# A change to a kernel

A Trainium2 kernel in raw Bass. Each change is traced through the code before it is run; then its result is given, and at the end why.

## The inputs

From the reference program:

~~~python
D_MODEL = 1024
BATCH = 1
SEQ = 128
DEPTH = 1
DEC_BATCH = 1
DEC_SEQ = 512
PAST_LEN = 128
GRID_W = 64
N_DIFF_HEADS = 4
DIFF_HEAD_DIM = 64
ATT_WIDTH = N_DIFF_HEADS * 2 * DIFF_HEAD_DIM
N_FOURIER_GROUPS = 4
FOURIER_GROUP_DIM = 128
FOURIER_WIDTH = N_FOURIER_GROUPS * FOURIER_GROUP_DIM
MIX_WIDTH = ATT_WIDTH + FOURIER_WIDTH
IN_WIDTH = 3 * ATT_WIDTH + FOURIER_WIDTH
ROPE_BASE = 10000.0
Q_BLOCK = 128
N_PEER_HEADS = 8
PEER_KEY_DIM = 256
N_KEYS = 128
N_EXPERTS = N_KEYS * N_KEYS
PEER_TOPK = 16
TOKEN_BLOCK = 128
EPS = 1e-6
kernel_name = "hybrid_diffattn_fnet_peer_dit_step"
_drawn_inputs = setup_inputs
def setup_inputs(seed: int = 0) -> dict:
    key = jax.random.key(seed)
    ks = jax.random.split(key, 24)
    f32 = jnp.float32
    nrm = lambda k, shp, sc: jax.random.normal(k, shp, f32) * sc
    D = D_MODEL
    cshape = (DEC_BATCH, DEPTH, PAST_LEN, N_DIFF_HEADS, 2 * DIFF_HEAD_DIM)
    return {
        "x_prompt": nrm(ks[0], (BATCH, SEQ, D), 1.0),
        "x_sample": nrm(ks[1], (DEC_BATCH, DEC_SEQ, D), 1.0),
        "cache_k": nrm(ks[2], cshape, 1.0),
        "cache_v": nrm(ks[3], cshape, 1.0),
        "c": nrm(ks[4], (DEC_BATCH, D), 1.0),
        "c_ctx": nrm(ks[5], (D,), 1.0),
        "w_mod": nrm(ks[6], (DEPTH, D, 6 * D), D ** -0.5),
        "b_mod": nrm(ks[7], (DEPTH, 6 * D), 0.01),
        "norm1_g": 1.0 + nrm(ks[8], (DEPTH, D), 0.05),
        "w_in": nrm(ks[9], (DEPTH, D, IN_WIDTH), D ** -0.5),
        "lam_q1": nrm(ks[10], (DEPTH, DIFF_HEAD_DIM), 0.1),
        "lam_k1": nrm(ks[11], (DEPTH, DIFF_HEAD_DIM), 0.1),
        "lam_q2": nrm(ks[12], (DEPTH, DIFF_HEAD_DIM), 0.1),
        "lam_k2": nrm(ks[13], (DEPTH, DIFF_HEAD_DIM), 0.1),
        "subln_g": 1.0 + nrm(ks[14], (DEPTH, 2 * DIFF_HEAD_DIM), 0.05),
        "w_fourier": nrm(ks[15], (DEPTH, N_FOURIER_GROUPS, FOURIER_GROUP_DIM, FOURIER_GROUP_DIM), FOURIER_GROUP_DIM ** -0.5),
        "w_out": nrm(ks[16], (DEPTH, MIX_WIDTH, D), MIX_WIDTH ** -0.5),
        "norm2_g": 1.0 + nrm(ks[17], (DEPTH, D), 0.05),
        "w_query": nrm(ks[18], (DEPTH, D, N_PEER_HEADS * PEER_KEY_DIM), D ** -0.5),
        "sub_keys": nrm(ks[19], (DEPTH, N_PEER_HEADS, 2, N_KEYS, PEER_KEY_DIM // 2), (PEER_KEY_DIM // 2) ** -0.5),
        "expert_u": nrm(ks[20], (DEPTH, N_EXPERTS, D), D ** -0.5),
        "expert_v": nrm(ks[21], (DEPTH, N_EXPERTS, D), 0.5),
        "final_g": 1.0 + nrm(ks[22], (D,), 0.05),
    }
def setup_inputs(seed=0):
    import zlib
    import numpy as np
    out = dict(_drawn_inputs(seed))
    spreads = {}
    factors = {'lam_q1': 5.712}
    for name, (base, spread) in spreads.items():
        noise = np.random.default_rng([zlib.crc32(name.encode()), seed]).standard_normal(out[name].shape)
        drawn = base * np.exp(spread * noise) if base else spread * noise
        out[name] = __import__('jax').numpy.asarray(drawn.astype(out[name].dtype))
    for name, factor in factors.items():
        out[name] = (out[name] * factor).astype(out[name].dtype)
    return out
~~~

## The kernel

This version passes the check below. Parts that the changes do not touch are left out, as marked.

~~~python
import math
from contextlib import ExitStack
import numpy as np
import concourse.bass as bass
from concourse import mybir
ds = bass.ds
P = 128
D = 1024
KD = D // P
NBLK = 5
NSMP = 4
H = 4
DH = 64
NC = 512
HC = NC // 2
MOD_CH = 12
IN_CH = 4
OUT_CH = 2
KEYS_S = 640
PH = 8
# ... lines 21 to 23 left out
SLOTS = PH * TOPK
LAM_INIT = 0.8 - 0.6 * math.exp(-0.3 * 0)
EPS = 1e-6
NEG = -3.0e38
WRING = 3
NB1 = NKEY
# ... lines 30 to 41 stand in the diff
LR, RR1 = 4, 4
def _phase1_jobs():
    jobs = [(("mod", j), "act") for j in range(MOD_CH)]
# ... lines 45 to 55 left out
    for i, u in enumerate(units):
        jobs += [(("fcos",) + u, "act"), (("fsin",) + u, "dve")]
        if i:
# ... lines 59 to 79 stand in the diff
        self.pos = {name: n for n, (name, _) in enumerate(jobs)}
        self.who = [w for _, w in jobs]
        self.nbanks = nbanks
        self.total = len(jobs)
    def emptied(self, n):
        return self.who[n], sum(w == self.who[n] for w in self.who[:n + 1])
    def count(self, who):
        return sum(w == who for w in self.who)
def program(nc, xall, condT, w_mod, b_mod, norm1_g, w_in, lam4, subln_g, w_fourier, w_out, norm2_g,
# ... lines 89 to 92 left out
    B1, B2 = Banks(_phase1_jobs(), 8), Banks(_phase2_jobs(), 4)
    ctx = ExitStack()
    with ctx:
        def sb(name, shape, dt=f32):
            return ctx.enter_context(nc.sbuf_tensor(name, shape, dt))
        def sem(name):
            return ctx.enter_context(nc.semaphore(name))
        ident = sb("ident", [P, P])
        ones = sb("ones", [1, 32])
        lam = sb("lam", [P, 8])
# ... lines 103 to 108 stand in the diff
        ss4 = sb("ss4", [P, 2, H])
        iota = sb("iota", [P, NKEY])
        places = sb("places", [P, TOPK], bf16)
        idx = sb("idx", [P, 2, SLOTS], u32)
        idxn = sb("idxn", [P, 2, RR], u32)
        gates = sb("gates", [P, 2, SLOTS])
        dots = sb("dots", [P, 2, SLOTS])
        sel = sb("sel", [P, 2, SLOTS])
        gsum = sb("gsum", [P, 2, PH])
        rhs_more = sb("rhs_more", [P, QUAD, NKEY])
        XO, G2O, MO, BO, WO, CO = 0, 5120, 7168, 13312, 18432, 35840
# ... lines 120 to 123 left out
        def cutout(lo, n, rows=slice(0, P)):
            return arena[rows, lo:lo + n] if lo < WO else arena_w[rows, lo - WO:lo - WO + n]
        X = cutout(XO, 5120).rearrange("p (b d) -> p b d", b=NBLK)
# ... lines 127 to 134 left out
        H1 = cutout(WO + WRING * KD * NC, 5120).rearrange("p (b d) -> p b d", b=NBLK)
        H2 = [cutout(BO, D)] + [cutout(WO + (MOD_CH + IN_CH) % WRING * KD * NC + b * D, D) for b in range(NSMP)]
        mixT = cutout(WO + WRING * KD * NC, 5120).rearrange("p (k t) -> p k t", k=KD)
# ... lines 138 to 144 stand in the diff
        keys = cutout(BO + 3072, 2048).rearrange("p (g n) -> p g n", g=16)
        gbuf = cutout(WO, NKEY * P).rearrange("p (i t) -> p i t", i=NKEY)
# ... lines 147 to 155 left out
        top = cutout(XO + 2816, 128).rearrange("p (h j) -> p h j", h=PH)
# ... lines 157 to 162 left out
        selT = cutout(XO + 3584, 512).rearrange("p (r w t) -> p r w t", r=2, w=2)
        sel1 = cutout(XO + 4096, 128).bitcast(bf16).rearrange("p (r n) -> p r n", r=2)
        best = cutout(XO + 4352, 256).rearrange("p (h w j) -> p h w j", h=PH, w=2)
        besti = cutout(XO + 4608, 256).bitcast(u32).rearrange("p (h w j) -> p h w j", h=PH, w=2)
        pos = cutout(XO + 4864, 128).bitcast(u32).rearrange("p (h j) -> p h j", h=PH)
# ... lines 168 to 174 stand in the diff
        C_hi, C_lo = sb("C_hi", [P, 2, TD], f32r), sb("C_lo", [P, 2, TD], f32r)
        act_t = sb("act_t", [P, 2, TD])
        rows_late = sb("rows_late", [P, 2, D])
        gap = sb("gap", [P, CO - WO - 4096 - 2048 - 8 * TD - 2 * D])
        hT_hi, hT_lo = sb("hT_hi", [P, KD, TD], f32r), sb("hT_lo", [P, KD, TD], f32r)
# ... lines 180 to 206 left out
        x1_d = nc.dram_tensor("x1_scratch", (NBLK * P, D), f32, kind="Internal").ap()
        gates_d = nc.dram_tensor("gates_scratch", (NB1, P, TD), f32, kind="Internal").ap()
        h2_d = nc.dram_tensor("h2_scratch", (P, D), f32, kind="Internal").ap()
        ps = ctx.enter_context(nc.psum_tensor("ps", [P, 8, NC], f32))
# ... lines 211 to 214 left out
        s_chunk_used = sem("s_chunk_used")
        s_xr = [sem(f"s_xr{b}") for b in range(NBLK)]
        s_out = sem("s_out")
        s_set = sem("s_set"); s_exps = sem("s_exps"); s_sil = sem("s_sil")
        s_lamsum = sem("s_lamsum"); s_lamexp = sem("s_lamexp"); s_lam = sem("s_lam")
        s_fill1 = sem("s_fill1"); s_act1 = sem("s_act1"); s_dve1 = sem("s_dve1")
        s_rows = sem("s_rows"); s_bc = sem("s_bc")
        s_sq1 = sem("s_sq1"); s_var1 = sem("s_var1"); s_rstd1 = sem("s_rstd1"); s_h1 = sem("s_h1"); s_mod2 = sem("s_mod2")
        s_scores = sem("s_scores"); s_amax = sem("s_amax"); s_exp = sem("s_exp"); s_w = sem("s_w")
        s_wT = sem("s_wT"); s_wTc = sem("s_wTc"); s_pv = sem("s_pv"); s_praw = sem("s_praw"); s_asq = sem("s_asq"); s_avar = sem("s_avar")
        s_arstd = sem("s_arstd"); s_att = sem("s_att"); s_attT = sem("s_attT"); s_mix = sem("s_mix")
        s_fill2 = sem("s_fill2"); s_act2 = sem("s_act2"); s_dve2 = sem("s_dve2")
# ... lines 227 to 234 stand in the diff
        s_vin = [sem(f"s_vin{i}") for i in range(2)]
        s_gin = [sem(f"s_gin{i}") for i in range(2)]
        s_uhi = sem("s_uhi"); s_ulo = sem("s_ulo"); s_vhi = sem("s_vhi"); s_vlo = sem("s_vlo")
        s_a = sem("s_a"); s_ge = sem("s_ge"); s_c = sem("s_c"); s_chi = sem("s_chi"); s_clo = sem("s_clo")
        s_v = sem("s_v"); s_h2out = sem("s_h2out"); s_h2in = sem("s_h2in")
        s_row = [sem(f"s_row{i}") for i in range(RR)]
        s_used = sem("s_used"); s_gelu = sem("s_gelu"); s_coef = sem("s_coef")
        s_x2 = sem("s_x2"); s_sq3 = sem("s_sq3"); s_var3 = sem("s_var3"); s_rstd3 = sem("s_rstd3"); s_y = sem("s_y")
        s_step = sem("s_step"); s_setp = sem("s_setp")
        DFT_C = MOD_CH + IN_CH
# ... lines 245 to 253 left out
        UNITS = [(b, h) for b in range(NBLK) for h in range(H)]
        block = ctx.enter_context(nc.Block())
        @block.sync
        def _(sp):
            for i in range(CHUNKS):
# ... lines 259 to 262 left out
                if i < MOD_CH:
                    src = w_mod_v[:, :, i * NC:(i + 1) * NC]
                elif i < DFT_C:
                    c = [IN_COL[x] for x in ("k", "q", "v", "f")][i - MOD_CH]
                    src = w_in_v[:, :, c * NC:(c + 1) * NC]
                elif i == DFT_C:
                    src = dft_seq_d
                else:
                    c = i - OUT_C
                    src = w_out_v[:, :, c * NC:(c + 1) * NC]
                sp.dma_start(chunk[:, i % WRING], src).then_inc(s_chunk[i % WRING], 16)
                if i == DFT_C - 1:
# ... lines 275 to 283 stand in the diff
            sp.dma_start(wq7, w_query_v[:, 7, :]).then_inc(s_wq7, 16)
# ... lines 285 to 291 stand in the diff
            def load_v(n, r):
                sp.dma_start(V_in[:, r], expert_v[ds(n * P, P), :] if not isinstance(n, int)
                             else expert_v[n * P:(n + 1) * P, :]).then_inc(s_vin[r], 16)
            def load_gates(n, j):
                sp.dma_start(gate_in[:, j], gates_d[ds(n, 1)].rearrange("a p t -> (a p) t") if not isinstance(n, int)
                             else gates_d[n]).then_inc(s_gin[j], 16)
# ... lines 298 to 311 stand in the diff
                load_v(j, j)
                load_gates(j, j)
            sp.wait_ge(s_acc0, 1)
            sp.wait_ge(s_h2out, 16)
            sp.dma_start(H2s, h2_d).then_inc(s_h2in, 16)
            sp.wait_ge(s_hTlo, 1)
            sp.wait_ge(s_gev, QUADS * NDEN)
# ... lines 319 to 346 left out
        def _(pool):
# ... lines 348 to 351 left out
            def spread_mod(j):
                pool.wait_ge(s_rows, j + 1)
                part, half = j // 2, j % 2
                for q in range(4):
                    c = q % 2
                    cols = slice(half * NC + q // 2 * HC, half * NC + (q // 2 + 1) * HC)
# ... lines 358 to 377 left out
            def stage_rows(k, i, g, count):
                at = (2 * i + g) * RR
                src = idx[:, k, at:at + RR] if isinstance(i, int) else idx[:, k, ds(at, RR)]
# ... lines 381 to 411 left out
        def _(act):
# ... lines 413 to 434 left out
            for j in range(MOD_CH):
                src = bank1("mod", j)
# ... lines 437 to 450 left out
            for b in range(NBLK):
                for half in range(2):
                    src = bank1("hT", b, half).rearrange("p (k t) -> p k t", k=4)
# ... lines 454 to 480 left out
            def mix_out(u):
                s, g = u
                src = bank1("fmix", s, g)
# ... lines 484 to 487 left out
            for i, u in enumerate(units):
                w = NC if u[0] else P
                src = bank1("fcos", *u)
# ... lines 491 to 496 left out
            def exps(i):
                b, h = UNITS[i]
                for m in range(2):
# ... lines 500 to 505 left out
                    act.activation(dst, ps[:, 2 * m:2 * m + z_, 0:n_], ACT.Exp, bias=amax[:, i % 2, m:m + 1],
                                   accum_out=asum[:, i % 2, m:m + 1]).then_inc(s_exp, 1)
# ... lines 508 to 517 left out
            def att_squares(b):
# ... lines 519 to 523 left out
                for h in range(H):
                    ins = act.activation(squares[:, h * P:(h + 1) * P], att[:, h * P:(h + 1) * P], ACT.Square,
                                         accum_out=ss4[:, 0, h:h + 1])
# ... lines 527 to 533 left out
            for i in range(len(UNITS) + 3):
                if i + 1 < len(UNITS):
                    exps(i + 1)
                if i < len(UNITS):
                    weights_out(i)
                if i % H == 0 and i:
# ... lines 540 to 557 stand in the diff
                    act.wait_ge(s_gq, q - LR + 1)
                act.activation(lhs1[q % LR], ps[:, 6 + q % 2, :].rearrange("p (t n) -> p t n", t=QUAD),
                               ACT.Square).then_inc(s_dsq, 1)
                act.wait_ge(s_dsq, q + 1)
                act.activation(lhs1[q % LR], lhs1[q % LR], ACT.Relu, bias=1.0, scale=-1.0).then_inc(s_lhs1, 1)
            def dense_gates(b, p):
                q = (b - 1) * QUADS + p
                act.wait_ge(s_gq, q + 1)
                act.copy(gbuf[:, :, p * QUAD:(p + 1) * QUAD],
                         ps[:, 4 + q % 2, :].rearrange("p (t n) -> p n t", t=QUAD)).then_inc(s_gev, 1)
                if p + LR - 1 < QUADS:
                    one_hot(q + LR - 1)
# ... lines 570 to 597 stand in the diff
                        act.wait_ge(s_h2out, 16)
                    if bd:
                        dense_gates(bd, p)
            def split_u(n, r, k):
                act.wait_ge(s_uin[r], 16 * k)
                act.copy(U_hi[:, r], U_in[:, r]).then_inc(s_uhi, 1)
# ... lines 604 to 608 left out
            def experts(i, first, last):
                for j in range(2):
# ... lines 611 to 614 left out
                    act.activation(act_t[:, j], ps[:, j, 0:TD], ACT.Gelu).then_inc(s_ge, 1)
# ... lines 616 to 618 left out
                    act.copy(C_hi[:, j], act_t[:, j]).then_inc(s_chi, 1)
                    if not (last and j):
                        split_v(n + 1, 1 - j, i + 1 + j, first and j == 0)
            def dots_gelu(k):
                act.wait_ge(s_used, (k + 1) * SLOTS)
# ... lines 624 to 629 stand in the diff
                experts(i, False, False)
            dots_gelu(0)
# ... lines 632 to 642 left out
        def _(dve):
            steps = [0]
            def link(ins):
                steps[0] += 1
                ins.then_inc(s_step, 1)
                dve.wait_ge(s_step, steps[0])
# ... lines 649 to 685 left out
            def rope(c, b, count):
# ... lines 687 to 701 left out
                for w in range(2):
                    sw = sin[:, :, w, :].unsqueeze(1).broadcast_to([P, 8, 2, 16])
                    ins = dve.tensor_tensor(t1[:, :, :, w, :], zu[:, :, :, 1 - w, :], sw, ALU.mult)
# ... lines 705 to 718 left out
            for i, u in enumerate(units):
                w = NC if u[0] else P
                src = bank1("fsin", *u)
# ... lines 722 to 761 left out
                    att_norm(i // H - 1)
            def bank2(*name):
# ... lines 764 to 789 stand in the diff
                return steps[0]
# ... lines 791 to 795 left out
            def key_tops(b, g, bd=0, share=(0, 0, 0)):
                bank = bank2("score", b, g).rearrange("p (h w n) -> p h w n", h=2, w=2)
                chains = [(hh, w) for hh in range(2) for w in range(2)]
                done = [note(dve.max(best[:, 2 * g + hh, w, 0:8], bank[:, hh, w, :])) for hh, w in chains]
                gate_quads(bd, share[0])
                for c, (hh, w) in enumerate(chains):
                    h = 2 * g + hh
                    dve.wait_ge(s_step, done[c])
                    dve.max_index(besti[:, h, w, 0:8], best[:, h, w, 0:8], bank[:, hh, w, :])
                    ins = dve.match_replace(rest[hh][:, w, :], best[:, h, w, 0:8], bank[:, hh, w, :], NEG)
                    done[c] = note(ins)
                gate_quads(bd, share[1])
                for c, (hh, w) in enumerate(chains):
                    dve.wait_ge(s_step, done[c])
                    done[c] = note(dve.max(best[:, 2 * g + hh, w, 8:16], rest[hh][:, w, :]))
                gate_quads(bd, share[2])
                for c, (hh, w) in enumerate(chains):
                    h = 2 * g + hh
                    dve.wait_ge(s_step, done[c])
                    ins = dve.max_index(besti[:, h, w, 8:16], best[:, h, w, 8:16], rest[hh][:, w, :])
                    if c == 3:
                        ins.then_inc(s_dve2, 1)
            def pair_tops(g, bd=0, share=(0, 0, 0)):
                hs = slice(2 * g, 2 * g + 2)
                dve.tensor_tensor(cand[:, :, 0:16], best[:, hs, 0, 0:1].broadcast_to([P, 2, 16]),
                                  best[:, hs, 1, :], ALU.add)
                dve.tensor_tensor(cand[:, :, 72:80], best[:, hs, 0, 8:16],
                                  best[:, hs, 1, 0:1].broadcast_to([P, 2, 8]), ALU.add)
                sums = note(dve.tensor_tensor(cand[:, :, 16:72].rearrange("p h (i j) -> p h i j", i=7),
                                              best[:, hs, 0, 1:8].unsqueeze(3).broadcast_to([P, 2, 7, 8]),
                                              best[:, hs, 1, 0:8].unsqueeze(2).broadcast_to([P, 2, 7, 8]), ALU.add))
                done = [sums, sums]
                gate_quads(bd, share[0])
                for hh in range(2):
                    dve.wait_ge(s_step, done[hh])
                    done[hh] = note(dve.max(top[:, 2 * g + hh, 0:8], cand[:, hh, :]))
                gate_quads(bd, share[1])
                for hh in range(2):
                    h = 2 * g + hh
                    dve.wait_ge(s_step, done[hh])
                    dve.max_index(pos[:, h, 0:8], top[:, h, 0:8], cand[:, hh, :])
                    done[hh] = note(dve.match_replace(cand2[hh], top[:, h, 0:8], cand[:, hh, :], NEG))
                gate_quads(bd, share[2])
                for hh in range(2):
                    dve.wait_ge(s_step, done[hh])
                    done[hh] = note(dve.max(top[:, 2 * g + hh, 8:16], cand2[hh]))
                for hh in range(2):
                    h = 2 * g + hh
                    dve.wait_ge(s_step, done[hh])
                    done[hh] = note(dve.max_index(pos[:, h, 8:16], top[:, h, 8:16], cand2[hh]))
            def select(n, bd=0, share=(0, 0, 0, 0)):
                b = ORDER[n]
                link(dve.tensor_copy(gsum[:, 1, :], top[:, :, 0]))
                dve.tensor_tensor(top[:, :, :], top[:, :, :],
                                  gsum[:, 1, :].unsqueeze(2).broadcast_to([P, PH, TOPK]),
                                  ALU.subtract).then_inc(s_top, 1)
                link(dve.tensor_copy(idxf.rearrange("p h w j -> p (h w j)"), besti[:, :, :, :].rearrange("p h w j -> p (h w j)")))
                dve.tensor_scalar(posb[:, :, :], pos[:, :, :], 3, None, ALU.logical_shift_right)
                link(dve.tensor_scalar(pos[:, :, :], pos[:, :, :], 7, None, ALU.bitwise_and))
                link(dve.scalar_tensor_tensor(out=far, in0=flat(posb), scalar=9.0, in1=flat(pos),
                                              op0=ALU.is_equal, op1=ALU.mult))
                dve.tensor_scalar(rowf, flat(posb), -1.0, 0.0, ALU.add, ALU.max)
                dve.tensor_scalar(colf, flat(posb), 1.0, 8.0, ALU.is_equal, ALU.mult)
# ... lines 859 to 866 stand in the diff
                                           places[:, :].unsqueeze(1).broadcast_to([P, SLOTS, TOPK]), ALU.is_equal))
                    o4 = onehot.rearrange("p (h s) j -> p h s j", h=PH)
                    eqs = note(dve.tensor_tensor(o4, o4, idxf[:, :, w, :].unsqueeze(2).broadcast_to([P, PH, TOPK, TOPK]), ALU.mult))
# ... lines 870 to 876 stand in the diff
            def gate_weights(n):
                b = ORDER[n]
                dve.wait_ge(s_gexp, n + 1)
                link(dve.tensor_reduce(gsum[:, 0, :], top[:, :, :], AX.X, ALU.add))
                link(dve.reciprocal(gsum[:, 0, :], gsum[:, 0, :]))
                dve.tensor_tensor(gates[:, min(b, 1), :].rearrange("p (h j) -> p h j", h=PH), top[:, :, :],
                                  gsum[:, 0, :].unsqueeze(2).broadcast_to([P, PH, TOPK]), ALU.mult).then_inc(s_gate, 1)
            def gate_rows(b, p):
                if p == 0:
                    dve.wait_ge(s_selT, b)
# ... lines 887 to 893 left out
                ins.then_inc(s_rhs1, 1)
            def ranking(n, b, bd, keys_share, pairs_share, select_share):
                for g in range(4):
                    key_tops(b, g, bd, keys_share if g else (0,) + keys_share[1:])
                    dve.wait_ge(s_step, steps[0])
# ... lines 899 to 924 stand in the diff
                    dve.wait_ge(s_gin[j], 16 * (i + 1))
                    dve.wait_ge(s_ge, n + 1)
                    dve.tensor_tensor(act_t[:, j], act_t[:, j], gate_in[:, j], ALU.mult).then_inc(s_c, 1)
# ... lines 928 to 932 left out
                    dve.tensor_tensor(C_lo[:, j], act_t[:, j], C_hi[:, j].bitcast(f32), ALU.subtract).then_inc(s_clo, 1)
# ... lines 934 to 937 left out
            def dot_row(k):
                def go(i, q):
# ... lines 940 to 944 left out
                    dve.scalar_tensor_tensor(out=rowr[q], in0=rowr[q], scalar=1.0, in1=h2row[k],
                                             op0=ALU.mult, op1=ALU.mult, accum_out=dst).then_inc(s_used, 1)
                return go
            def add_row(k):
                def go(i, q):
# ... lines 950 to 953 left out
                    dve.scalar_tensor_tensor(out=accS[:, k], in0=rowr[q], scalar=c, in1=accS[:, k],
                                             op0=ALU.mult, op1=ALU.add).then_inc(s_used, 1)
# ... lines 956 to 962 stand in the diff
                if n == 0:
                    dve.wait_ge(s_xf, 16 * NBLK)
# ... lines 965 to 974 left out
                dve.tensor_tensor(XF[:, b], XF[:, b], a, ALU.add).then_inc(s_x2, 1)
            def norm3(n):
# ... lines 977 to 980 left out
                dve.tensor_scalar(ss[:, b:b + 1], ss[:, b:b + 1], 1.0 / D, EPS, ALU.mult, ALU.add).then_inc(s_var3, 1)
# ... lines 982 to 989 stand in the diff
            dve.memset(cutout(XO, 2 * D), 0.0).then_inc(s_acc0, 1)
# ... lines 991 to 1011 left out
        def _(pe):
# ... lines 1013 to 1169 left out
            def bank2(*name):
                i = B2.pos[name]
                if i >= 4:
                    who, n = B2.emptied(i - 4)
                    pe.wait_ge(s_act2 if who == "act" else s_dve2, n)
                return ps[:, i % 4, :]
            pe.wait_ge(s_mix, NBLK)
# ... lines 1177 to 1190 stand in the diff
                    for k in range(4):
                        last = nc.tensor.transpose(out[:, k * P:(k + 1) * P],
                                                   H2[b][:, (4 * half + k) * P:(4 * half + k + 1) * P], ident[:, :])
                    last.then_inc(s_fill2, 1)
            def query(b, g, j):
                i = B2.pos[("query", b, g)]
                out = bank2("query", b, g) if j == 0 else ps[:, i % 4, :]
# ... lines 1198 to 1204 stand in the diff
            def score(b, g):
                out = bank2("score", b, g)
                pe.wait_ge(s_act2, B2.emptied(B2.pos[("query", b, g)])[1])
# ... lines 1208 to 1210 left out
                last.then_inc(s_fill2, 1)
            def whole_query(b, g):
                for j in range(4):
# ... lines 1214 to 1224 stand in the diff
                q = (b - 1) * QUADS + p
# ... lines 1226 to 1232 stand in the diff
                                 start=False, stop=True).then_inc(s_diff, 1)
            def dense_gates(b, p):
                q = (b - 1) * QUADS + p
                pe.wait_ge(s_lhs1, q + 1)
                pe.wait_ge(s_rhs1, q + 1)
                if q >= 2:
                    pe.wait_ge(s_gev, q - 1)
                for t in range(QUAD):
                    last = nc.tensor.matmul(ps[:, 4 + q % 2, t * P:(t + 1) * P], lhs1[q % LR][:, t, :],
                                            rhs1[q % RR1][:, t, :], start=True, stop=True)
# ... lines 1243 to 1264 stand in the diff
                        dense_gates(bd, p)
            def products3(out, hi, lo, rhi, rlo, start, stop):
# ... lines 1267 to 1269 left out
            def scores_u(n, j, first):
                pe.wait_ge(s_ulo, n + 1)
                if not first:
                    pe.wait_ge(s_ge, n - 1)
                for k in range(KD):
                    last = products3(ps[:, j, 0:TD], U_hi[:, j, k, :], U_lo[:, j, k, :],
                                     hT_hi[:, k, :], hT_lo[:, k, :], k == 0, k == KD - 1)
                last.then_inc(s_a, 1)
# ... lines 1278 to 1287 left out
            def experts(i, first, last):
                for j in range(2):
                    n = i * 2 + j
                    if not (last and j):
                        scores_u(n + 1, 1 - j, first and j == 0)
                    sums_v(n, j, first and j == 0, last and j == 1)
# ... lines 1294 to 1301 stand in the diff
            experts(PAIRS - 1, False, True)
def _constants():
# ... lines 1304 to 1350 left out
~~~

## The check

Each version is built for the chip and then run in the instruction-level simulator with its race detector on. The run must end, and the outputs must be finite and agree with the reference within bounds. A version can fail by a data race, a semaphore race, a deadlock, NaN or inf, wrong values, a read of memory that it has not written, or a refusal by the build. The simulator fills memory that was never written with NaN and refuses most reads of bytes that still belong to an earlier tile.

## Change 1, to the kernel above

~~~diff
--- before.py
+++ after.py
@@ -30,12 +30,12 @@
 NDEN = 3
 TD = NDEN * P
 PAIRS = NB1 // 2
-SPARSE = (4, 0)
+SPARSE = (0, 4)
 RPB = 4
 RR = 8
 SEG = NB1 // 4
-ORDER = (1, 2, 3, 4, 0)
-FIN = (4, 0, 1, 2, 3)
+ORDER = (0, 1, 2, 3, 4)
+FIN = (0, 4, 1, 2, 3)
 QUAD = 4
 QUADS = P // QUAD
 HALFQ = QUADS // 2
@@ -59,21 +59,21 @@
             jobs.append((("fmix",) + units[i - 1], "act"))
     jobs.append((("fmix",) + units[-1], "act"))
     return jobs
+def dense_at(n):
+    return n - 1 if 2 <= n <= NDEN + 1 else 0
 def _phase2_jobs():
-    jobs = []
-    for b in range(NBLK):
-        jobs += [(("merge", b, half), "dve") for half in range(2)]
-    for b in range(NBLK):
-        jobs += [(("h2T", b, half), "act") for half in range(2)]
     def query(b, g):
         return [(("query", b, g), "act"), (("score", b, g), "dve")]
-    jobs += query(ORDER[0], 0) + query(ORDER[0], 1)
-    for n, b in enumerate(ORDER):
-        if n and n <= NDEN:
-            jobs.append((("selT", n), "act"))
-        jobs += query(b, 2) + query(b, 3)
+    def turned(b):
+        return [(("h2T", b, half), "act") for half in range(2)]
+    jobs = turned(0) + query(0, 0) + query(0, 1) + query(0, 2) + query(0, 3) + turned(1)
+    jobs += turned(2) + query(1, 0) + query(1, 1)
+    for n in range(1, NBLK):
+        jobs += query(n, 2) + query(n, 3)
+        if n == 1:
+            jobs += turned(3) + turned(4)
         if n + 1 < NBLK:
-            jobs += query(ORDER[n + 1], 0) + query(ORDER[n + 1], 1)
+            jobs += query(n + 1, 0) + query(n + 1, 1)
     return jobs
 class Banks:
     def __init__(self, jobs, nbanks):
@@ -103,6 +103,7 @@
         gsub = sb("gsub", [P, 1])
         powe = sb("powe", [P, 8])
         ss = sb("ss", [P, NBLK])
+        ss2 = sb("ss2", [P, 2, NBLK])
         rstd = sb("rstd", [P, NBLK])
         amax = sb("amax", [P, 2, 2])
         asum = sb("asum", [P, 2, 2])
@@ -138,7 +139,9 @@
         G2 = cutout(G2O, 2048).rearrange("p (c d) -> p c d", c=2)
         M = cutout(MO, 6144).rearrange("p (c w d) -> p c w d", c=2, w=3)
         SC2, SH2, G1 = range(3)
-        h2T = cutout(MO, 5120).rearrange("p (k t) -> p k t", k=KD)
+        h2T = cutout(MO, 5120).rearrange("p (b k t) -> p b k t", b=NBLK, k=KD)
+        gated = cutout(CO + 14336, D)
+        squared = rhs_more.rearrange("p t n -> p (t n)")
         fing = cutout(MO + 5120, 1024)
         wq7 = cutout(BO + 1024, 2048)
         wq = cutout(CO, 7 * 2048).rearrange("p (k n) -> p k n", k=7)
@@ -168,7 +171,7 @@
         posb = cutout(XO + 4992, 128).bitcast(u32).rearrange("p (h j) -> p h j", h=PH)
         accS = cutout(XO, 2 * D).rearrange("p (s d) -> p s d", s=2)
         H2s = cutout(XO + 2 * D, D)
-        h2row = (H2s, H2[0])
+        h2row = (H2[0], H2s)
         XF = cutout(MO, 5120).rearrange("p (b d) -> p b d", b=NBLK)
         V_in, gate_in = sb("V_in", [P, 2, D]), sb("gate_in", [P, 2, TD])
         V_hi, V_lo = sb("V_hi", [P, 2, D], f32r), sb("V_lo", [P, 2, D], f32r)
@@ -227,8 +230,8 @@
         s_x1 = sem("s_x1"); s_sq2 = sem("s_sq2"); s_var2 = sem("s_var2"); s_rstd2 = sem("s_rstd2"); s_h2 = sem("s_h2")
         s_top = sem("s_top"); s_gexp = sem("s_gexp"); s_idx = sem("s_idx"); s_gate = sem("s_gate")
         s_staged = sem("s_staged"); s_ix = sem("s_ix")
-        s_spill = sem("s_spill"); s_xf = sem("s_xf"); s_wq7 = sem("s_wq7")
-        s_selT = sem("s_selT"); s_diff = sem("s_diff"); s_dsq = sem("s_dsq"); s_lhs1 = sem("s_lhs1"); s_rhs1 = sem("s_rhs1")
+        s_spill = [sem(f"s_spill{b}") for b in range(NBLK)]; s_merge = sem("s_merge"); s_gated = sem("s_gated"); s_xf = sem("s_xf"); s_wq7 = sem("s_wq7")
+        s_selT = sem("s_selT"); s_selfill = sem("s_selfill"); s_diff = sem("s_diff"); s_dsq = sem("s_dsq"); s_lhs1 = sem("s_lhs1"); s_rhs1 = sem("s_rhs1")
         s_gq = sem("s_gq"); s_gev = sem("s_gev"); s_gout = [sem(f"s_gout{i}") for i in range(2)]
         s_hThi = sem("s_hThi"); s_hTlo = sem("s_hTlo"); s_acc0 = sem("s_acc0")
         s_uin = [sem(f"s_uin{i}") for i in range(2)]
@@ -275,9 +278,9 @@
                     sp.wait_ge(s_h1, NBLK)
                     sp.dma_start(dftC, dft_ch_d).then_inc(s_dft, 16)
                     sp.dma_start(wf, w_fourier).then_inc(s_dft, 16)
-            sp.wait_ge(s_wT, len(UNITS))
+            sp.wait_ge(s_chunk_used, DFT_C + 1)
             for b in range(NBLK):
-                sp.dma_start(X[:, b], xall[b * P:(b + 1) * P, :]).then_inc(s_xr[b], 16)
+                sp.dma_start(H2[b], xall[b * P:(b + 1) * P, :]).then_inc(s_xr[b], 16)
             sp.wait_ge(s_mix, NBLK)
             sp.wait_ge(s_out, 32)
             sp.dma_start(wq, w_query_v[:, 0:7, :]).then_inc(s_wq, 16)
@@ -285,7 +288,7 @@
             sp.dma_start(keys, keysT).then_inc(s_keys, 16)
             for b in range(NBLK):
                 sp.wait_ge(s_x1, 2 * (b + 1))
-                sp.dma_start(x1_d[b * P:(b + 1) * P, :], X[:, b]).then_inc(s_spill, 16)
+                sp.dma_start(x1_d[b * P:(b + 1) * P, :], H2[b]).then_inc(s_spill[b], 16)
             def load_u(n, r):
                 sp.dma_start(U_in[:, r], expert_uT[ds(n, 1)].rearrange("a p k n -> (a p) k n") if not isinstance(n, int)
                              else expert_uT[n]).then_inc(s_uin[r], 16)
@@ -298,14 +301,15 @@
             sp.wait_ge(s_h2, NBLK)
             sp.dma_start(h2_d, H2[4]).then_inc(s_h2out, 16)
             for b in range(1, NDEN + 1):
+                if b == NDEN:
+                    sp.wait_ge(s_fill2, B2.total)
+                    for j in range(2):
+                        load_u(j, j)
                 for half in range(2):
-                    sp.wait_ge(s_gev, QUADS * (b - 1) + QUADS // 2 * (half + 1))
+                    sp.wait_ge(s_gev, QUADS * (b - 1) + HALFQ * (half + 1))
                     t0 = half * (P // 2)
                     sp.dma_start(gates_d[:, :, (b - 1) * P + t0:(b - 1) * P + t0 + P // 2].rearrange("i p t -> p i t"),
                                  gbuf[:, :, t0:t0 + P // 2]).then_inc(s_gout[half], 16)
-            sp.wait_ge(s_fill2, B2.total)
-            for j in range(2):
-                load_u(j, j)
             for half in range(2):
                 sp.wait_ge(s_gout[half], 16 * NDEN)
             for j in range(2):
@@ -540,18 +544,22 @@
                     att_squares(i // H - 1)
                 if i % H == 2 and i > H:
                     att_out(i // H - 1)
-            for b in range(NBLK):
+            def squares2(b):
                 act.wait_ge(s_x1, 2 * (b + 1))
-                act.activation(H2[b], X[:, b], ACT.Square, accum_out=ss[:, b:b + 1]).then_inc(s_sq2, 1)
+                for half in range(2):
+                    if 2 * b + half:
+                        act.wait_ge(s_sq2, 2 * b + half)
+                    act.activation(squared, H2[b][:, half * NC:(half + 1) * NC], ACT.Square,
+                                   accum_out=ss2[:, half, b:b + 1]).then_inc(s_sq2, 1)
             def bank2(*name):
                 i = B2.pos[name]
                 act.wait_ge(s_fill2, i + 1)
                 return ps[:, i % 4, :]
-            act.wait_ge(s_h2, NBLK)
-            for b in range(NBLK):
+            def turned(b):
+                act.wait_ge(s_h2, NBLK if b >= 3 else b + 1)
                 for half in range(2):
                     src = bank2("h2T", b, half).rearrange("p (k t) -> p k t", k=4)
-                    act.copy(h2T[:, 4 * half:4 * half + 4, b * P:(b + 1) * P], src).then_inc(s_act2, 1)
+                    act.copy(h2T[:, b, 4 * half:4 * half + 4, :], src).then_inc(s_act2, 1)
             def one_hot(q):
                 act.wait_ge(s_diff, q + 1)
                 if q >= LR:
@@ -570,28 +578,45 @@
             def query_out(b, g):
                 act.copy(qTq, bank2("query", b, g).rearrange("p (g t) -> p g t", g=4)).then_inc(s_act2, 1)
             def sel_out(b):
-                act.copy(selT[:, b % 2], bank2("selT", b)[:, 0:2 * P].rearrange("p (w t) -> p w t", w=2)).then_inc(s_act2, 1)
-                act.wait_ge(s_act2, B2.emptied(B2.pos[("selT", b)])[1])
-                act.nop().then_inc(s_selT, 1)
+                act.wait_ge(s_selfill, b)
+                act.copy(selT[:, b % 2], ps[:, 6, 0:2 * P].rearrange("p (w t) -> p w t", w=2)).then_inc(s_selT, 1)
                 for p in range(LR - 1):
                     one_hot((b - 1) * QUADS + p)
-            act.wait_ge(s_spill, 16 * NBLK)
-            query_out(ORDER[0], 0)
-            query_out(ORDER[0], 1)
-            for n, b in enumerate(ORDER):
-                if 1 <= n <= NDEN:
-                    sel_out(n)
-                ahead = [(b, 2), (b, 3)] + ([(ORDER[n + 1], 0), (ORDER[n + 1], 1)] if n + 1 < NBLK else [])
-                bd = n if 1 <= n <= NDEN else 0
+            def softmax_exp(n):
+                act.wait_ge(s_top, n + 1)
+                act.activation(top[:, :, :], top[:, :, :], ACT.Exp).then_inc(s_gexp, 1)
+            squares2(0)
+            squares2(1)
+            turned(0)
+            query_out(0, 0)
+            query_out(0, 1)
+            squares2(2)
+            query_out(0, 2)
+            squares2(3)
+            query_out(0, 3)
+            turned(1)
+            turned(2)
+            squares2(4)
+            query_out(1, 0)
+            query_out(1, 1)
+            softmax_exp(0)
+            for n in range(1, NBLK):
+                bd = dense_at(n)
+                if bd:
+                    sel_out(bd)
+                ahead = [(n, 2), (n, 3)] + ([(n + 1, 0), (n + 1, 1)] if n + 1 < NBLK else [])
                 for p in range(QUADS):
                     if p % 8 == 7 and p // 8 < len(ahead):
                         query_out(*ahead[p // 8])
+                    if n == 1 and p == HALFQ:
+                        turned(3)
+                        turned(4)
                     if p == HALFQ and n + 1 == NBLK:
                         act.wait_ge(s_fill2, B2.total)
-                        act.copy(hT_hi[:, :, :], h2T[:, :, P:P + TD]).then_inc(s_hThi, 1)
-                    if p == QUADS - 4:
-                        act.wait_ge(s_top, n + 1)
-                        act.activation(top[:, :, :], top[:, :, :], ACT.Exp).then_inc(s_gexp, 1)
+                        act.copy(hT_hi.rearrange("p k (b t) -> p k b t", b=NDEN),
+                                 h2T[:, 1:1 + NDEN].rearrange("p b k t -> p k b t")).then_inc(s_hThi, 1)
+                    if p == QUADS - 4 and bd != NDEN:
+                        softmax_exp(n)
                     if bd >= 2 and p in (0, HALFQ):
                         act.wait_ge(s_gout[p // HALFQ], 16 * (bd - 1))
                     if bd == 1 and p == 0:
@@ -624,6 +649,7 @@
                 act.activation(dots[:, k, :], dots[:, k, :], ACT.Gelu).then_inc(s_gelu, 1)
             split_u(0, 0, 1)
             split_u(1, 1, 1)
+            softmax_exp(NBLK - 1)
             split_v(0, 0, 1, True)
             experts(0, True, False)
             with act.Fori(1, PAIRS // 2) as i:
@@ -764,26 +790,26 @@
                 i = B2.pos[name]
                 dve.wait_ge(s_fill2, i + 1)
                 return ps[:, i % 4, :]
-            def make_h2(b):
-                c = min(b, 1)
-                dve.wait_ge(s_sq2, b + 1)
-                dve.tensor_scalar(ss[:, b:b + 1], ss[:, b:b + 1], 1.0 / D, EPS, ALU.mult, ALU.add).then_inc(s_var2, 1)
-                dve.wait_ge(s_rstd2, b + 1)
-                link(dve.scalar_tensor_tensor(out=H2[b], in0=X[:, b], scalar=rstd[:, b:b + 1],
-                                              in1=M[:, c, SC2, :], op0=ALU.mult, op1=ALU.mult))
-                dve.tensor_tensor(H2[b], H2[b], M[:, c, SH2, :], ALU.add).then_inc(s_h2, 1)
-            for b in range(NBLK):
+            def merged(b):
                 c = min(b, 1)
                 dve.wait_ge(s_xr[b], 16)
                 for half in range(2):
+                    i = 2 * b + half
                     cols = slice(half * NC, (half + 1) * NC)
-                    src = bank2("merge", b, half)
-                    dve.tensor_tensor(H2[b][:, cols], src, M[:, c, G1, cols], ALU.mult).then_inc(s_dve2, 1)
-                    dve.wait_ge(s_dve2, B2.emptied(B2.pos[("merge", b, half)])[1])
-                    dve.tensor_tensor(X[:, b, cols], X[:, b, cols], H2[b][:, cols], ALU.add).then_inc(s_x1, 1)
-                if b:
-                    make_h2(b - 1)
-            make_h2(NBLK - 1)
+                    dve.wait_ge(s_merge, i + 1)
+                    dve.tensor_tensor(gated[:, cols], ps[:, 4 + i % 4, :], M[:, c, G1, cols], ALU.mult).then_inc(s_gated, 1)
+                    dve.wait_ge(s_gated, i + 1)
+                    dve.tensor_tensor(H2[b][:, cols], H2[b][:, cols], gated[:, cols], ALU.add).then_inc(s_x1, 1)
+            def make_h2(b):
+                c = min(b, 1)
+                dve.wait_ge(s_sq2, 2 * (b + 1))
+                link(dve.tensor_tensor(ss[:, b:b + 1], ss2[:, 0, b:b + 1], ss2[:, 1, b:b + 1], ALU.add))
+                dve.tensor_scalar(ss[:, b:b + 1], ss[:, b:b + 1], 1.0 / D, EPS, ALU.mult, ALU.add).then_inc(s_var2, 1)
+                dve.wait_ge(s_rstd2, b + 1)
+                dve.wait_ge(s_spill[b], 16)
+                link(dve.scalar_tensor_tensor(out=H2[b], in0=H2[b], scalar=rstd[:, b:b + 1],
+                                              in1=M[:, c, SC2, :], op0=ALU.mult, op1=ALU.mult))
+                dve.tensor_tensor(H2[b], H2[b], M[:, c, SH2, :], ALU.add).then_inc(s_h2, 1)
             def note(ins):
                 steps[0] += 1
                 ins.then_inc(s_step, 1)
@@ -859,8 +885,8 @@
                 link(dve.tensor_tensor(lowf, flat(pos), far, ALU.subtract))
                 dve.tensor_tensor(ranks[:, 0, :], rowf, far, ALU.add)
                 link(dve.tensor_tensor(ranks[:, 1, :], colf, lowf, ALU.add))
-                if 1 <= n <= NDEN:
-                    dve.wait_ge(s_fill2, B2.pos[("selT", n)] + 1)
+                if bd:
+                    dve.wait_ge(s_selfill, bd)
                 for w in range(2):
                     gate_quads(bd, share[2 * w])
                     link(dve.tensor_tensor(onehot, ranks[:, w, :].unsqueeze(2).broadcast_to([P, SLOTS, TOPK]),
@@ -870,7 +896,7 @@
                     gate_quads(bd, share[2 * w + 1])
                     dve.wait_ge(s_step, eqs)
                     link(dve.tensor_reduce(sel[:, w, :], onehot, AX.X, ALU.add))
-                dve.tensor_copy(sel1[:, n % 2, :], sel[:, 1, :])
+                dve.tensor_copy(sel1[:, b % 2, :], sel[:, 1, :])
                 if b in SPARSE:
                     dve.scalar_tensor_tensor(out=idx[:, SPARSE.index(b), :], in0=sel[:, 0, :], scalar=float(NKEY), in1=sel[:, 1, :],
                                              op0=ALU.mult, op1=ALU.add).then_inc(s_idx, 1)
@@ -899,26 +925,58 @@
                     pair_tops(g, bd, pairs_share)
                 dve.wait_ge(s_step, steps[0])
                 select(n, bd, select_share)
+            def ranked(b, g):
+                key_tops(b, g)
+                dve.wait_ge(s_step, steps[0])
+                pair_tops(g)
+            merged(0)
+            merged(1)
+            make_h2(0)
             dve.wait_ge(s_out, 32)
-            dve.wait_ge(s_spill, 16 * NBLK)
             dve.tensor_copy(identb, ident[:, :])
             dve.tensor_scalar(downb, iota[:, :], -1.0, None, ALU.mult)
             link(dve.memset(onesb, 0.0))
             dve.memset(onesb[0:1, :], 1.0)
-            for n, b in enumerate(ORDER):
-                bd = n if 1 <= n <= NDEN else 0
-                ranking(n, b, bd, (1, 2, 1), (0, 1, 1), (2, 2, 2, 3))
-                if n + 1 == NBLK:
-                    dve.wait_ge(s_hThi, 1)
-                    dve.tensor_tensor(hT_lo[:, :, :], h2T[:, :, P:P + TD], hT_hi[:, :, :].bitcast(f32),
-                                      ALU.subtract).then_inc(s_hTlo, 1)
-                gate_weights(n)
+            make_h2(1)
+            ranked(0, 0)
+            ranked(0, 1)
+            merged(2)
+            ranked(0, 2)
+            make_h2(2)
+            merged(3)
+            ranked(0, 3)
+            make_h2(3)
+            merged(4)
+            dve.wait_ge(s_step, steps[0])
+            select(0)
+            make_h2(4)
+            gate_weights(0)
             def split_u(n, r):
                 dve.wait_ge(s_uhi, n + 1)
                 dve.tensor_tensor(U_lo[:, r], U_in[:, r], U_hi[:, r].bitcast(f32), ALU.subtract).then_inc(s_ulo, 1)
             def split_v(n, r):
                 dve.wait_ge(s_vhi, n + 1)
                 dve.tensor_tensor(V_lo[:, r], V_in[:, r], V_hi[:, r].bitcast(f32), ALU.subtract).then_inc(s_vlo, 1)
+            for n in range(1, NBLK):
+                bd = dense_at(n)
+                if bd != NDEN:
+                    ranking(n, n, bd, (1, 2, 1), (0, 1, 1), (2, 2, 2, 3))
+                else:
+                    for g in range(3):
+                        key_tops(n, g, bd, (2, 3, 2) if g else (0, 2, 2))
+                        dve.wait_ge(s_step, steps[0])
+                        pair_tops(g, bd, (1, 2, 1) if g else (2, 2, 2))
+                    dve.wait_ge(s_hThi, 1)
+                    dve.tensor_tensor(hT_lo.rearrange("p k (b t) -> p k b t", b=NDEN),
+                                      h2T[:, 1:1 + NDEN].rearrange("p b k t -> p k b t"),
+                                      hT_hi.rearrange("p k (b t) -> p k b t", b=NDEN).bitcast(f32),
+                                      ALU.subtract).then_inc(s_hTlo, 1)
+                    split_u(0, 0)
+                    ranked(n, 3)
+                    split_u(1, 1)
+                    dve.wait_ge(s_step, steps[0])
+                    select(n, 0)
+                gate_weights(n)
             def experts(i, last, row):
                 for j in range(2):
                     n = i * 2 + j
@@ -956,7 +1014,7 @@
                 return go
             def coefs(k):
                 dve.wait_ge(s_gelu, k + 1)
-                dve.tensor_tensor(dots[:, k, :], dots[:, k, :], gates[:, 1 - k, :], ALU.mult).then_inc(s_coef, 1)
+                dve.tensor_tensor(dots[:, k, :], dots[:, k, :], gates[:, k, :], ALU.mult).then_inc(s_coef, 1)
                 dve.wait_ge(s_coef, k + 1)
             def residual(n):
                 b = FIN[n]
@@ -982,8 +1040,6 @@
                 dve.wait_ge(s_rstd3, n + 1)
                 dve.scalar_tensor_tensor(out=XF[:, b], in0=XF[:, b], scalar=rstd[:, b:b + 1], in1=fing,
                                          op0=ALU.mult, op1=ALU.mult).then_inc(s_y, 1)
-            split_u(0, 0)
-            split_u(1, 1)
             split_v(0, 0)
             dve.wait_ge(s_gate, NBLK)
             dve.wait_ge(s_gq, QUADS * NDEN)
@@ -1177,14 +1233,17 @@
             pe.wait_ge(s_exp, 2 * len(UNITS))
             chunk_ready(OUT_C)
             chunk_ready(OUT_C + 1)
-            for b in range(NBLK):
+            def merge(b):
                 for half in range(2):
-                    out = bank2("merge", b, half)
+                    i = 2 * b + half
+                    out = ps[:, 4 + i % 4, :]
+                    if i >= 4:
+                        pe.wait_ge(s_gated, i - 3)
                     for k in range(KD):
                         last = nc.tensor.matmul(out, mixT[:, k, b * P:(b + 1) * P], chunk[:, (OUT_C + half) % WRING, k, :],
                                                 start=(k == 0), stop=(k == KD - 1))
-                    last.then_inc(s_fill2, 1)
-            for b in range(NBLK):
+                    last.then_inc(s_merge, 1)
+            def turn(b):
                 pe.wait_ge(s_h2, b + 1)
                 for half in range(2):
                     out = bank2("h2T", b, half)
@@ -1198,7 +1257,7 @@
                 c = (4 * g + j) * P
                 for k in range(KD):
                     last = nc.tensor.matmul(out[:, j * P:(j + 1) * P], wq[:, k, c:c + P] if k < 7 else wq7[:, c:c + P],
-                                            h2T[:, k, b * P:(b + 1) * P],
+                                            h2T[:, b, k, :],
                                             start=(k == 0), stop=(k == KD - 1))
                 if j == 3:
                     last.then_inc(s_fill2, 1)
@@ -1214,11 +1273,14 @@
                     query(b, g, j)
                 score(b, g)
             def selT_fill(b):
-                pe.wait_ge(s_gate, b)
-                out = bank2("selT", b)
+                pe.wait_ge(s_gate, b + 1)
+                out = ps[:, 6, :]
+                if b > 1:
+                    pe.wait_ge(s_dsq, QUADS * (b - 1))
                 for w, src in enumerate((sel[:, 0, :], gates[:, 1, :])):
                     last = nc.tensor.transpose(out[:, w * P:(w + 1) * P], src, ident[:, :])
-                last.then_inc(s_fill2, 1)
+                last.then_inc(s_selfill, 1)
+                pe.wait_ge(s_selT, b)
                 for p in range(LR - 1):
                     differences(b, p)
             def differences(b, p):
@@ -1226,7 +1288,7 @@
                 if q >= 2:
                     pe.wait_ge(s_dsq, q - 1)
                 out = ps[:, 6 + q % 2, :]
-                nc.tensor.matmul(out, sel1[:, (b - 1) % 2, :],
+                nc.tensor.matmul(out, sel1[:, b % 2, :],
                                  identb[:, p * QUAD:(p + 1) * QUAD].unsqueeze(2).broadcast_to([P, QUAD, NKEY]),
                                  start=True, stop=False)
                 nc.tensor.matmul(out, onesb[:, :], downb[:, :].unsqueeze(1).broadcast_to([P, QUAD, NKEY]),
@@ -1243,22 +1305,43 @@
                 last.then_inc(s_gq, 1)
                 if p + LR - 1 < QUADS:
                     differences(b, p + LR - 1)
+            def turned(b):
+                pe.wait_ge(s_act2, B2.emptied(B2.pos[("h2T", b, 1)])[1])
+            merge(0)
+            merge(1)
+            turn(0)
             pe.wait_ge(s_wq, 16)
             pe.wait_ge(s_wq7, 16)
             pe.wait_ge(s_keys, 16)
-            pe.wait_ge(s_act2, B2.emptied(B2.pos[("h2T", NBLK - 1, 1)])[1])
-            whole_query(ORDER[0], 0)
-            whole_query(ORDER[0], 1)
-            for n, b in enumerate(ORDER):
-                bd = n if 1 <= n <= NDEN else 0
+            turned(0)
+            whole_query(0, 0)
+            whole_query(0, 1)
+            merge(2)
+            whole_query(0, 2)
+            merge(3)
+            whole_query(0, 3)
+            turn(1)
+            turn(2)
+            merge(4)
+            turned(1)
+            whole_query(1, 0)
+            whole_query(1, 1)
+            pe.wait_ge(s_gated, 2 * NBLK)
+            for n in range(1, NBLK):
+                bd = dense_at(n)
                 if bd:
                     selT_fill(bd)
-                ahead = [(b, 2), (b, 3)]
+                ahead = [(n, 2), (n, 3)]
                 if n + 1 < NBLK:
-                    ahead += [(ORDER[n + 1], 0), (ORDER[n + 1], 1)]
+                    ahead += [(n + 1, 0), (n + 1, 1)]
                 for p in range(QUADS + 1):
                     if p % 8 == 0 and 0 < p <= 8 * len(ahead):
                         score(*ahead[p // 8 - 1])
+                    if n == 1 and p == HALFQ:
+                        turn(3)
+                        turn(4)
+                    if p == HALFQ and n + 1 < NBLK:
+                        turned(n + 1)
                     if p % 2 == 0 and p < 8 * len(ahead):
                         query(*ahead[p // 8], p // 2 % 4)
                     if bd and p < QUADS:
@@ -1294,8 +1377,8 @@
             pe.wait_ge(s_hTlo, 1)
             pe.wait_ge(s_act2, B2.count("act"))
             pe.wait_ge(s_dve2, B2.count("dve"))
+            scores_u(0, 0, True)
             pe.wait_ge(s_gev, QUADS * NDEN)
-            scores_u(0, 0, True)
             experts(0, True, False)
             with pe.Fori(1, PAIRS - 1) as i:
                 experts(i, False, False)
~~~

### Trace

1. The hunks, in order.
- Constants: `SPARSE=(0,4)`, `ORDER` the identity, `FIN=(0,4,1,2,3)`.
- Jobs: merges and selT leave the four-bank ring; `h2T` jobs are interleaved; `dense_at(n)` gives 0,0,1,2,3 for n=0..4.
- Buffers: new `ss2`; `h2T` becomes [b,k,t]; `gated` at CO+14336; `squared` over `rhs_more`; `h2row` swapped.
- Semaphores: `s_spill` per block, plus `s_merge`, `s_gated`, `s_selfill`.
- SP: x goes into `H2[b]` after `s_chunk_used`; x1 is spilled from `H2`; `load_u` moves before the last gate stores.
- ACT: half squares, `turned`, `sel_out` from bank 6, new order, later last exp.
- DVE: `merged`, `make_h2`, `ranked`, a special n=4, `split_u` earlier.
- PE: merges in banks 4 to 7, selT in bank 6, `turn`/`turned`, `scores_u(0,0)` before the `s_gev` wait.

2. Ring order. Jobs start h00 h01 q00 s00 q01 s01 q02 s02 q03 s03 h10 h11 h20 h21 q10 s10 q11 s11. PE issues `turn(0)`, four whole queries, `turn(1)`, `turn(2)`, then (1,0) and (1,1), the same order. ACT drains h00 h01 q00 q01 q02 q03 h10 h11 h20 h21 q10 q11, so the `emptied` counts hold. At n=1 PE does score(1,3), `turn(3)`, `turn(4)`, then query(2,0) at p=16; ACT drains q13 at p=15, the turned pairs at p=16 and q20 at p=23. Jobs agree.

3. Does the opening deadlock? DVE merges 0 and 1 need `s_merge` 1..4, which PE gives without a gated wait. `make_h2(0)` needs `s_sq2` 2 and `s_spill[0]`; SP reaches that spill after `s_mix` and `s_out`, neither of which depends on it. `ranked(0,0)` needs s00, which needs q00 drained, after `squares2(1)` and `turned(0)`: available. `merged(2)` needs PE `merge(2)` after s01, and `s_gated` 1 and 2 for i=4,5: met. ACT then squares block 2 and drains q02, s02 follows, and `ranked(0,2)` runs. `merged(3)` and q03 repeat this. `turn(1)` half 1 reuses s02's bank (key_tops(0,2) done); `turn(2)` half 1 reuses s03's, freed by `ranked(0,3)`, which precedes `merged(4)`. `squares2(4)` follows `turned(2)`, whose `s_h2` wait needs only 3. `make_h2(4)` and `gate_weights(0)` then finish. No cycle.

4. Does the new `h2T` overwrite live modulation? M has c=0 at MO..+3072 and c=1 at +3072..+6144. Blocks 0, 1, 2 of `h2T` fall on c=0's SC2, SH2, G1, used by block 0 only; `turned` waits `s_h2` at least 1, after `merged(0)` and `make_h2(0)`. Blocks 3 and 4 fall on c=1 and wait `NBLK if b >= 3`. Closed.

5. Merge banks. Banks 0 to 3 held attention scores and were freed by `s_exp`; banks 4 to 7 are new to merging. PE has `wait_ge(s_mix, NBLK)` first. The printed ordering puts the last attention copy before that count, but the phase 1 use of banks 4 to 7 is left out. Inside the merge, i=4 waits `s_gated` 1 and i=9 waits 6. Before the dense part PE waits `s_gated` 10, so banks 4 to 7 are drained.

6. selT in bank 6. For b=2, `s_dsq >= 32` means that all differences of b=1 were read. The transpose is followed by `pe.wait_ge(s_selT, b)`, raised by ACT's copy itself, so differences cannot overwrite or collide. `s_gate >= b+1` is `gate_weights(b)`. `sel1[b%2]` is written at n=b and read at n=b+1, while select(b+1) writes the other half. Closed.

7. At n=4, `select(n, 0)` skips `s_selfill` 3, yet rewrites `sel`; `gates[:,1]` follows. Is PE's read of them unordered? DVE issued gate_rows(3,0), which has `dve.wait_ge(s_selT, b)`; `s_selT` 3 follows `s_selfill` 3. Ordered transitively.

8. Quad counts. n=2,3: keys 3+4·3=15, pairs 2·4=8, select 9, total 32. n=4: keys 4+7+7=18, pairs 6+4+4=14, total 32. Score(4,3) at PE p=16 needs key_tops(4,1), whose last quad is 16 and needs dense gate 12 through the ring of four: already issued. `s_hThi` needs ACT no further than p=16, and `B2.total` is reached at PE p=16. DVE can reach that wait only after its quads; ACT does not wait back. `split_u(0,0)` waits on ACT after its dense loop, whose rows are all made. ACT's `softmax_exp(4)` follows both U splits, while DVE makes `s_top` 5 after `split_u(1,1)`. No cycle.

9. SP at b=3 waits `s_fill2` total before storing gates. ACT's dense block 3 waits `s_gout` 32 per half, both from b=1,2 stores issued earlier. No cycle. U buffers after `hT_*`: `wq` covers CO..+14336 and hT takes 8·384·2=6144 of it; the exact U lines are left out, but overlay on `wq` is safe after `B2.total`.

10. H2[1..4] lie at WO+4096..+8192, chunk slot 16%3=1; `s_chunk_used >= 17` frees it, and chunks 17 and 18 use slots 2 and 0. `gbuf` covers these bytes but first is written at n=2, after `turned(4)` and, for the spill of H2[4], `wait_ge(s_h2out, 16)`. H2[0] is at BO: phase 1 users of BO are left out, so the early DMA there cannot be cleared from print. The same holds for `gated` at CO+14336, first written before DVE's `s_out` wait.

11. In-place H2: x1 stored by SP, read by ACT, overwritten by `make_h2` after `s_sq2` and `s_spill[b]`. Both reads are closed. `gated` is read only after `s_gated`; its reuse by the next block is a write after an older read on the Vector queue, and between the two stands the `s_gated` wait for the other half's multiply, which is issued after that read ("PSUM — Partial Sum Buffer" in the Trainium skill calls that queue strict FIFO), so that wait covers the read. `squared` is rewritten under `s_sq2` waits; DVE uses `rhs_more` only from n=2.

12. Operands. The hT copies have three free dims (k,b,t) plus the partition, as other DVE operands like `[P,2,7,8]` have; GpSimd gets no PSUM. `scores_u(0,0)` writes bank 0 after `s_act2` and `s_dve2` totals, apart from banks 4 and 5 still being drained. `sums_v` comes after `s_gev`. Space grows by 40 bytes in `ss2`; the arena total cannot be formed.

13. Values. k=0 is block 0: `H2[0]`, `gates[:,0]`, FIN[0]=0; k=1 is block 4: `H2s` from h2_d, `gates[:,1]`, last written by n=4. The gate blocks 1 to 3 land at columns (b-1)·P, matching `h2T[:,1:4]`. Pool's start condition on `s_idx` is left out.

14. No printed line shows a fault. The riskiest access is the early load of x into `H2`; its chunk-slot part closes at `sp.wait_ge(s_chunk_used, DFT_C + 1)`, while BO and CO+14336 remain unseen and would give a data race if live. The forecast is a pass, with that reserve.

Verdict before the run: it passes the check (chance of passing: 71 in 100).

### Result

The version passed the check. It also gave the right result on a Trainium2 chip.

## Why change 1 passed

A near version deadlocked:

~~~text
DeadlockException: Deadlock detected!
simulate(): machine quiescent with 50 timeline(s) still parked — deadlock:
  core 0 I-123: parked on SemWait { wait: SyncWait { sync_type: semaphore, id: 152, ant_name: Some("s_fill2"), wait_mode: sem_ge_imm, wait_value: Some(53), wait_reg: None }, receive_overhead_ns: 0 }
  core 0 I-1854: parked on SemWait { wait: SyncWait { sync_type: semaphore, id: 180, ant_name: Some("s_gq"), wait_mode: sem_ge_imm, wait_value: Some(65), wait_reg: None }, receive_overhead_ns: 8 }
[cut]
~~~

From that version to this one (the hunks that bear on the fault; 3 others are left out):

~~~diff
--- before.py
+++ after.py
@@ -70,6 +70,4 @@
     jobs += turned(2) + query(1, 0) + query(1, 1)
     for n in range(1, NBLK):
-        if dense_at(n):
-            jobs.append((("selT", dense_at(n)), "act"))
         jobs += query(n, 2) + query(n, 3)
         if n == 1:
@@ -581,7 +579,6 @@
                 act.copy(qTq, bank2("query", b, g).rearrange("p (g t) -> p g t", g=4)).then_inc(s_act2, 1)
             def sel_out(b):
-                act.copy(selT[:, b % 2], bank2("selT", b)[:, 0:2 * P].rearrange("p (w t) -> p w t", w=2)).then_inc(s_act2, 1)
-                act.wait_ge(s_act2, B2.emptied(B2.pos[("selT", b)])[1])
-                act.nop().then_inc(s_selT, 1)
+                act.wait_ge(s_selfill, b)
+                act.copy(selT[:, b % 2], ps[:, 6, 0:2 * P].rearrange("p (w t) -> p w t", w=2)).then_inc(s_selT, 1)
                 for p in range(LR - 1):
                     one_hot((b - 1) * QUADS + p)
@@ -967,7 +964,7 @@
                 else:
                     for g in range(3):
-                        key_tops(n, g, bd, (2, 3, 2) if g else (0, 3, 2))
+                        key_tops(n, g, bd, (2, 3, 2) if g else (0, 2, 2))
                         dve.wait_ge(s_step, steps[0])
-                        pair_tops(g, bd, (1, 2, 1) if g else (1, 2, 2))
+                        pair_tops(g, bd, (1, 2, 1) if g else (2, 2, 2))
                     dve.wait_ge(s_hThi, 1)
                     dve.tensor_tensor(hT_lo.rearrange("p k (b t) -> p k b t", b=NDEN),
@@ -1278,8 +1275,11 @@
             def selT_fill(b):
                 pe.wait_ge(s_gate, b + 1)
-                out = bank2("selT", b)
+                out = ps[:, 6, :]
+                if b > 1:
+                    pe.wait_ge(s_dsq, QUADS * (b - 1))
                 for w, src in enumerate((sel[:, 0, :], gates[:, 1, :])):
                     last = nc.tensor.transpose(out[:, w * P:(w + 1) * P], src, ident[:, :])
-                last.then_inc(s_fill2, 1)
+                last.then_inc(s_selfill, 1)
+                pe.wait_ge(s_selT, b)
                 for p in range(LR - 1):
                     differences(b, p)
~~~

The tightest place is block 4's ranking beside dense block 3. `RR1` is 4, so a fifth unconsumed rhs row must wait for `s_gq` 65. The wait line itself is left out.

In the near version `selT` sat in the four-bank ring. With job numbers counted from 0, query (4,2) was job 49 and reused the bank of job 45, score (4,0). PE calls `query` before `dense_gates(3, 0)`, so it needed `key_tops(4, 0)` to finish. With shares `(0, 3, 2)`, that call makes five rows before its `s_dve2` increment. The fifth needs `s_gq` 65, which only the blocked dense gate can raise. This is a cycle. The message fits: 53 is that version's `B2.total`, so the wait on it is likely SP's or Pool's: in this cycle ACT stops at `dense_gates(3, 0)`, before its own wait on that total at `p == HALFQ`. I-1854 on `s_gq` 65 is likely DVE's fifth row or ACT's `dense_gates(3, 0)`.

Here `selT` uses `out = ps[:, 6, :]` under its own semaphores. The total is 50, and query (4,2) is job 46, reusing job 42, query (4,0), which ACT empties without DVE. The shares `(0, 2, 2)` also make only four rows. By count either edit breaks this cycle, but the shares alone would not be enough. With `selT` still in the ring, query (4,3) would be job 51 and reuse job 47, score (4,1). PE needs that bank at p=8, with `s_gq` at most 72, while the seventeenth row, the last of `key_tops(4, 1)`, needs `s_gq` 77. Taking `selT` out of the ring removes both cycles. Neither edit was run alone. The deciding rule, ring depth against waits, comes from the code.

The trace in hindsight. The forecast was right. Step 8 came nearest to the cause: its totals 18 + 14 = 32 hold, and score (4,3) does wait for `key_tops(4, 1)`, whose last quad is 16. That is the tighter of the two score waits: 16 dense gates are issued by then and 13 are needed. It left out the looser one: score (4,2), job 47, waits for `key_tops(4, 0)`, whose last quad is 3. Step 2 checked the job order but did not ask what leaving `selT` in the ring would do. Steps 5, 9, 10 and 13 rested partly on left-out lines; the pass settles for the simulator the doubts over banks 4 to 7, BO and CO+14336. The separate chip run gave the right result.

To carry over. When jobs leave or join a shared bank ring while another engine interleaves ring-limited rows, recompute which job each bank reuse waits for, and count the rows made before that job's release against the row ring's depth plus the rows already consumed when that reuse is reached.
